# A change to a kernel

A Trainium2 kernel in raw Bass. Each change is traced through the code before it is run; then its result is given, and at the end why.

## The inputs

From the reference program:

~~~python
D_MODEL = 1024
BATCH = 1
SEQ = 512
DEPTH = 1
PLE_DIM = 256
ATTN_HEADS = 8
ATTN_KV_HEADS = 2
ATTN_HEAD_DIM = 64
ATTN_GROUPS = ATTN_HEADS // ATTN_KV_HEADS
WINDOW = 128
ATTN_BLOCK = 128
ROPE_THETA = 10000.0
DN_HEADS = 4
DN_HEAD_DIM = 128
DN_CONV = 4
DN_CHUNK = 64
D_FF = 4 * D_MODEL
EPS = 1e-6
ATTN_Q = ATTN_HEADS * ATTN_HEAD_DIM
ATTN_KV = ATTN_KV_HEADS * ATTN_HEAD_DIM
DN_W = DN_HEADS * DN_HEAD_DIM
MIX_WIDTH = ATTN_Q + DN_W
SPLIT_SIZES = (ATTN_Q, ATTN_KV, ATTN_KV, DN_W, DN_W, DN_W, DN_W, DN_HEADS, DN_HEADS)
D_IN = sum(SPLIT_SIZES)
CONV_CH = 3 * DN_W
RET_HEADS = 4
RET_DK = 128
RET_DV = 256
RET_CHUNK = 128
DIFF_HEADS = 4
DIFF_DK = 128
DIFF_DV = 256
Q_BLOCK = 128
N_GROUPS = 4
EXPERTS_PER_GROUP = 8
N_EXPERTS = 32
TOP_K = 2
D_EXPERT = 512
MOE_BLOCK = 128
RET_QK = 512
RET_V = 1024
DIFF_QK = 1024
DIFF_V = 1024
IN_OFFSETS = (512, 1024, 2048, 3072, 4096, 5120, 6144, 7168)
D_IN_2 = 8192
_drawn_inputs = setup_inputs
def setup_inputs(seed=0):
    out = dict(first_inputs(seed))
    for name, value in second_inputs(seed + 1).items():
        if name != "x":
            out[name + "_2"] = value
    return out
def setup_inputs(seed=0):
    import zlib
    import numpy as np
    out = dict(_drawn_inputs(seed))
    spreads = {}
    factors = {'sinks': 4.029,
     'norm_ple': 12.241,
     'lam_k2_2': 2.759,
     'diff_norm_2': 3.633,
     'b_router_expert_2': 3.697,
     'norm_final_2': 8.466,
     'b_router_group_2': 3.398}
    for name, (base, spread) in spreads.items():
        noise = np.random.default_rng([zlib.crc32(name.encode()), seed]).standard_normal(out[name].shape)
        drawn = base * np.exp(spread * noise) if base else spread * noise
        out[name] = __import__('jax').numpy.asarray(drawn.astype(out[name].dtype))
    for name, factor in factors.items():
        out[name] = (out[name] * factor).astype(out[name].dtype)
    return out
~~~

## The kernel

This version passes the check below. Parts that the changes do not touch are left out, as marked.

~~~python
from contextlib import ExitStack
import numpy as np
import concourse.bass as bass
from concourse import mybir
F32 = mybir.dt.float32
F32R = mybir.dt.float32r
I32 = mybir.dt.int32
ALU = mybir.AluOpType
ACT = mybir.ActivationFunctionType
AX = mybir.AxisListType.X
P = 128
D = 1024
T = 512
KT = D // P
TT = T // P
EPS = 1e-6
NEG = -1e30
AH, AKV, AHD = 8, 2, 64
GH = 4
W_AQ, W_AK, W_AV, W_DQ, W_DK, W_DV, W_DZ, W_DB = 0, 512, 640, 768, 1280, 1792, 2304, 2816
LEVELS = 7
RH = 4
# ... lines 23 to 28 left out
RAW, PAIR = 3, 2
# ... lines 30 to 37 left out
        d, half = m % width, width // 2
        r[m - d + (d + half) % width, m] = -1.0 if d < half else 1.0
    return r
def const_attn():
    half = AHD // 2
# ... lines 43 to 47 left out
    for g in range(AKV):
# ... lines 49 to 67 left out
def const_mix2():
# ... lines 69 to 74 left out
    for h in range(RH):
# ... lines 76 to 84 left out
    def at(self, name, unit=0):
        return self.sem, unit * len(self.names) + self.names.index(name) + 1
def build(nc, IN, out):
    ctx = ExitStack()
    with ctx:
# ... lines 90 to 103 left out
        def place(name, at, shape, dtype=F32):
# ... lines 105 to 110 left out
        o_wlo = o_whi + PAIR * CHUNK
        o_h = o_wlo + PAIR * CHUNK
# ... lines 113 to 118 left out
        whi = place("whi", o_whi, [P, PAIR, CHUNK], F32R)
        wlo = place("wlo", o_wlo, [P, PAIR, CHUNK], F32R)
        hT = place("hT", o_h, [P, KT, T])
        xhi = place("xhi", o_xhi, [P, KT, T], F32R)
        xlo = place("xlo", o_xlo, [P, KT, T], F32R)
        yhi = place("yhi", o_yhi, [P, KT, T], F32R)
        ylo = place("ylo", o_ylo, [P, KT, T], F32R)
# ... lines 126 to 140 left out
        ps = ctx.enter_context(nc.psum_tensor("ps", [P, 8, T], F32))
        raw_full = [sem(f"raw_full{s}") for s in range(RAW)]
        split_hi, split_done, chunk_used = sem("split_hi"), sem("split_done"), sem("chunk_used")
        chunks, used, unit_chunks = [], [], []
# ... lines 145 to 150 left out
        def unit(w, c0, cols=T, rows=(4, 4), done=None, on=None):
            u, at, mine = len(unit_chunks), 0, []
            if done is None:
                where = on if on is not None else 1 - unit_side[-1] if unit_side else 0
# ... lines 155 to 166 left out
            unit_chunks.append(mine)
            return u
        def load_chunk(sp, n):
            if n >= RAW:
                sp.wait_ge(split_done, n - RAW + 1)
# ... lines 172 to 174 left out
        def split_chunk(pool, n):
            _, rows, cols = chunks[n]
            w, r, s = rows * cols, n % RAW, n % PAIR
            pool.wait_ge(raw_full[r], 16 * (n // RAW + 1))
            if n >= PAIR:
                pool.wait_ge(*used[n - PAIR])
            nc.gpsimd.tensor_scalar(whi[:, s, 0:w], raw[:, r, 0:w], 1.0, 1.0, ALU.mult, ALU.mult).then_inc(split_hi, 1)
            pool.wait_ge(split_hi, n + 1)
            nc.gpsimd.tensor_tensor(wlo[:, s, 0:w], raw[:, r, 0:w], whi[:, s, 0:w].bitcast(F32),
                                    ALU.subtract).then_inc(split_done, 1)
        def chunk_high(act, n):
            _, rows, cols = chunks[n]
            w, r, s = rows * cols, n % RAW, n % PAIR
            act.wait_ge(raw_full[r], 16 * (n // RAW + 1))
            if n >= PAIR:
                act.wait_ge(*used[n - PAIR])
            nc.scalar.activation(whi[:, s, 0:w], raw[:, r, 0:w], ACT.Copy).then_inc(split_hi, 1)
        def chunk_low(dve, n):
            _, rows, cols = chunks[n]
            w, r, s = rows * cols, n % RAW, n % PAIR
            dve.wait_ge(split_hi, n + 1)
            nc.vector.tensor_tensor(wlo[:, s, 0:w], raw[:, r, 0:w], whi[:, s, 0:w].bitcast(F32), ALU.subtract).then_inc(split_done, 1)
        def three(o, lh, ll, rh, rl, start, stop):
            nc.tensor.matmul(o, lh, rh, start=start, stop=False)
            nc.tensor.matmul(o, lh, rl, start=False, stop=False)
            return nc.tensor.matmul(o, ll, rh, start=False, stop=stop)
        lin_full, lin_free = sem("lin_full"), [sem("lin_free0"), sem("lin_free1")]
# ... lines 202 to 208 stand in the diff
            k0 = 0
            for i, n in enumerate(mine):
                _, rows, cols = chunks[n]
                if only is not None and i != only:
                    k0 += rows
                    continue
                pe.wait_ge(split_done, n + 1)
                wh = whi[:, n % PAIR, 0:rows * cols].rearrange("p (k n) -> p k n", n=cols)
                wl = wlo[:, n % PAIR, 0:rows * cols].rearrange("p (k n) -> p k n", n=cols)
                for m in range(4):
                    c = slice(m * P, m * P + P)
                    if k0 == 0 and nth(u) >= 1:
                        pe.wait_ge(lin_free[side(u)], 4 * nth(u) - 3 + m)
                    if k0 == 0 and free is not None and m in free:
                        pe.wait_ge(*free[m])
                    for k in range(rows):
                        kk = k0 + k
                        if ready is not None and m == 0 and ready[1] + kk >= 0:
                            pe.wait_ge(ready[0], ready[1] + kk + 1)
                        if feature_major:
                            last = three(bank(u, m), wh[:, k, c], wl[:, k, c], hi[:, kk, :],
                                         lo[:, kk, :], kk == 0, kk == total - 1)
                        else:
                            last = three(bank(u, m), hi[:, kk, c], lo[:, kk, c], wh[:, k, :],
# ... lines 233 to 240 stand in the diff
                    between()
                k0 += rows
        def linear_tile(pe, u, a, m):
            hi, lo = a
            n, = unit_chunks[u]
            c = slice(m * P, m * P + P)
            if nth(u) >= 1:
                pe.wait_ge(lin_free[side(u)], 4 * nth(u) - 3 + m)
            if m == 0:
                pe.wait_ge(split_done, n + 1)
            wh = whi[:, n % PAIR, 0:CHUNK].rearrange("p (k n) -> p k n", n=T)
            wl = wlo[:, n % PAIR, 0:CHUNK].rearrange("p (k n) -> p k n", n=T)
            for k in range(4):
                last = three(bank(u, m), wh[:, k, c], wl[:, k, c], hi[:, k, :], lo[:, k, :], k == 0, k == 3)
            last.then_inc(lin_full, 1)
# ... lines 256 to 260 left out
        unit_chunks.pop()
        kv_chunks = (len(chunks) - 2, len(chunks) - 1)
        U_dz = unit(w_in, W_DZ, on=0)
# ... lines 264 to 291 left out
        U_dif, U_gd, gd_chunks = [], [], []
        gd_full, gd_out = sem("gd_full"), sem("gd_out")
        S_DIF = 1 - unit_side[-1]
        for half in range(2):
            us = [unit(w2, w + T * half, on=on) for w, on in ((W_FQ, S_DIF), (W_FK, 1 - S_DIF), (W_FV, S_DIF))]
            U_dif.append((us, len(chunks)))
            unit(w2, W_GD + T * half, done=(gd_full, 4 * half + 4))
            gd_chunks.append(unit_chunks.pop())
        U_do, do_at = [], len(chunks)
        for i in range(2):
            unit_side.append(1 - S_DIF if i == 0 else S_DIF)
            unit_nth.append(unit_side[:-1].count(unit_side[-1]))
            U_do.append(len(unit_chunks))
            unit_chunks.append([do_at + i, do_at + 2 + i])
        for part in range(2):
            for i in range(2):
                at = part * 4 * P
                chunks.append((IN["w_diff_o_2"][0][at:at + 4 * P, T * i:T * i + T].rearrange("(k p) n -> p k n", p=P), 4, T))
                if part == 0:
                    n_first[0] += 1
                    used.append((chunk_used, n_first[0]))
                else:
# ... lines 314 to 319 stand in the diff
                load_chunk(sp, issued[0])
                issued[0] += 1
        def stream_split(pool, upto_chunk):
            while done_split[0] < min(upto_chunk + PAIR, len(chunks)):
                split_chunk(pool, done_split[0])
                done_split[0] += 1
        nrm_sq, nrm_add, nrm_sum, nrm_t, nrm_hi = (sem(n) for n in ("nrm_sq", "nrm_add", "nrm_sum", "nrm_t", "nrm_hi"))
        norm_sq = place("norm_sq", o_arena + 13312, [P, 2, T])
        norm_acc = place("norm_acc", o_arena + 13312 + 2 * T, [P, T])
        norm_r = place("norm_r", o_arena + 15624, [P, T])
        norm_x = place("norm_x", o_arena + 15624 + T, [P, 2, T])
        nrm_log, nrm_root = sem("nrm_log"), sem("nrm_root")
        n_split = [0]
        def squares(act, i, ready, tiles=range(KT), by=None):
            for k in tiles:
                act.wait_ge(*ready(k))
                if k >= 2:
                    act.wait_ge(nrm_add, 6 * i - 6 + max(k - 2, 1))
                nc.scalar.activation(norm_sq[:, k % 2, :], hT[:, k, :], ACT.Square,
                                     scale=D ** -0.5 if by is None else by[:, k:k + 1]).then_inc(nrm_sq, 1)
# ... lines 340 to 355 left out
        def scale_tiles(dve, gain, shift=None, halfway=None):
            at = 8 * n_split[0]
            n_split[0] += 1
            def low(k):
                dve.wait_ge(nrm_hi, at + k + 1)
                hi = xhi[:, k, :].bitcast(F32)
                if shift is None:
                    ins = nc.vector.tensor_tensor(xlo[:, k, :], norm_x[:, k % 2, :], hi, ALU.subtract)
                else:
                    ins = nc.vector.scalar_tensor_tensor(xlo[:, k, :], norm_x[:, k % 2, :], shift[:, k:k + 1], hi,
                                                         ALU.add, ALU.subtract)
                ins.then_inc(x_ready, 1)
            for k in range(KT):
                if k == 5 and halfway is not None:
# ... lines 370 to 377 left out
        def high_tiles(act, j, shift=None):
            for k in range(KT):
                act.wait_ge(nrm_t, 8 * j + k + 1)
                if shift is None:
                    ins = nc.scalar.activation(xhi[:, k, :], norm_x[:, k % 2, :], ACT.Copy)
                else:
                    ins = nc.scalar.activation(xhi[:, k, :], norm_x[:, k % 2, :], ACT.Identity, bias=shift[:, k:k + 1])
# ... lines 385 to 404 left out
        qT = place("qT", o_arena, [P, TT, T])
        k_raw = place("k_raw", o_arena + 2048, [P, T])
        v_tok = place("v_tok", o_arena + 2560, [P, TT + 1, AKV, AHD + 1])
# ... lines 408 to 418 left out
        kT = place("kT", o_at, [P, AKV, P + T])
# ... lines 420 to 435 left out
        AU = [(n, g) for n in range(TT) for g in range(AKV)]
# ... lines 437 to 447 left out
        def rope(dve, t, plain, turned, dst):
            dve.wait_ge(rope_pe, t + 1)
            if t >= 2:
                dve.wait_ge(rope_done, t - 1)
            nc.vector.tensor_tensor(rope_c[:, t % 2, :], plain, cos1, ALU.mult).then_inc(rope_mul, 1)
            nc.vector.tensor_tensor(rope_s[:, t % 2, :], turned, sin1, ALU.mult).then_inc(rope_mul, 1)
            dve.wait_ge(rope_mul, 2 * t + 2)
            nc.vector.tensor_tensor(dst, rope_c[:, t % 2, :], rope_s[:, t % 2, :], ALU.add).then_inc(rope_done, 1)
# ... lines 456 to 460 left out
        def quad(name, at, dtype=F32):
# ... lines 462 to 495 left out
        def residual_tile(dve, u, r, m, norm=None, gain=None):
            dve.wait_ge(lin_full, 4 * u + m + 1)
            if gain is None:
# ... lines 499 to 503 left out
            if norm is not None and r >= 2:
# ... lines 505 to 555 left out
        mlp_first = unit_chunks[mlp_units[0]][0] + PAIR
# ... lines 557 to 573 left out
        def mod_out(dve, full, c0, n, at, scaled=None):
            dve.wait_ge(mod_full, full)
            nc.vector.tensor_tensor(mod[:, c0:c0 + n], at, vec[:, v_bada + c0:v_bada + c0 + n], ALU.add).then_inc(mod_done, 1)
            if scaled is not None:
# ... lines 578 to 590 left out
        LAST = mlp_units[-2:]
        C_PLE = unit_chunks[U_proj[0]] + unit_chunks[U_gate[0]] + unit_chunks[U_proj[1]] + unit_chunks[U_gate[1]]
# ... lines 593 to 599 left out
        rq, rk = place("rq", o_ret, [P, RH, T]), place("rk", o_ret + 2048, [P, RH, T])
# ... lines 601 to 632 left out
        with phase() as block:
            @block.sync
            def _(sp):
# ... lines 636 to 658 left out
                stream_in(sp, unit_chunks[LAST[0]][0])
                sp.wait_ge(ada_done, ADA)
                sp.dma_start(mod_hold, ada_acc[:, 3 * D:]).then_inc(mod_kept, 16)
                sp.dma_start(p_tok[:], IN["p"][0, 0].rearrange("(t p) n -> p t n", p=P)).then_inc(p_in, 16)
                stream_in(sp, ple_end)
                sp.wait_ge(ple_mul, KT)
                sp.dma_start(c_rot[:], IN["k_mix2"][:, 0:2 * P]).then_inc(rot_in, 16)
                sp.dma_start(inv_freq[:], IN["k_mix2"][:, 2 * P + RH * T:2 * P + RH * T + 8]).then_inc(rot_in, 16)
                sp.dma_start(pos_i[:], IN["positions_2"][0].partition_broadcast(P)).then_inc(pos_in, 16)
                stream_in(sp, ret_proj_end)
            @block.gpsimd
            def _(pool):
                nc.gpsimd.memset(small[:, 0:1], EPS)
                nc.gpsimd.memset(small[:, 1:2], 0.0)
                nc.gpsimd.memset(eps2_col, EPS * EPS).then_inc(eps_set, 1)
                for n in range(PAIR):
                    pool.wait_ge(raw_full[n % RAW], 16)
# ... lines 676 to 681 stand in the diff
                nc.gpsimd.memset(inv_t[:], 0.0).then_inc(zeroed, 1)
                pool.wait_ge(scan_new, 1)
                stream_split(pool, PHASE["wo"])
                done_split[0] = ple_end + 2
                stream_split(pool, ret_proj_end)
            @block.tensor
            def _(pe):
                pe.wait_ge(consts_in, 16)
                for t in range(TT):
                    pe.wait_ge(x_in[t], 16)
                    for k in range(KT):
                        last = nc.tensor.transpose(ps[:, k, t * P:t * P + P], x_tok[:, t, k * P:k * P + P], ident)
                        if t == TT - 1:
                            last.then_inc(turned, 1)
                pe.wait_ge(vecs_in, 16 * (len(vec_parts) + 1))
# ... lines 697 to 708 left out
                for i, u in enumerate(U_dn):
                    linear(pe, u, (xhi, xlo), ready=(x_ready, 0) if i == 0 else None)
                linear(pe, U_aq, (xhi, xlo))
                pe.wait_ge(ba_split, 2)
                pe.wait_ge(lin_free[side(U_dn[2])], 4 * (nth(U_dn[2]) + 1))
                for kk in range(KT):
                    last = three(ps[0:8, 3, :], wba_hi[:, kk, :], wba_lo[:, kk, :], xhi[:, kk, :], xlo[:, kk, :],
# ... lines 716 to 724 left out
                for half, n in enumerate(kv_chunks):
                    pe.wait_ge(split_done, n + 1)
                    wh = whi[:, n % PAIR, 0:4 * 2 * P].rearrange("p (k n) -> p k n", k=4)
                    wl = wlo[:, n % PAIR, 0:4 * 2 * P].rearrange("p (k n) -> p k n", k=4)
                    for k in range(4):
                        kk = 4 * half + k
                        last = three(ps[:, 2, :], wh[:, k, 0:P], wl[:, k, 0:P], xhi[:, kk, :], xlo[:, kk, :],
# ... lines 732 to 735 left out
                    for t in range(TT):
# ... lines 737 to 739 left out
                        for k in range(4):
                            kk = 4 * half + k
                            last = three(ps[:, 4 + t, 0:P], xhi[:, kk, c], xlo[:, kk, c], wh[:, k, P:2 * P],
# ... lines 743 to 747 left out
                    if not half:
                        last.then_inc(chunk_used, 1)
                        pe.wait_ge(ba_copied, 1)
                        for t in range(TT):
                            last = nc.tensor.transpose(ps[:, 3, 8 * t:8 * t + 8], ba_row[:, t * P:t * P + P], ident[0:8, 0:8])
                        last.then_inc(kv_full, 1)
                        sums(2)
                def swaps():
                    pe.wait_ge(attn_c, 16)
                    for t in range(TT):
                        pe.wait_ge(kv_out, t + 3)
                        nc.tensor.matmul(ps[:, 4 + t, :], swap1, qT[:, t, :], start=True, stop=True).then_inc(rope_pe, 1)
                def swap_key(g):
                    pe.wait_ge(rope_mul, 4 * g + 4)
                    nc.tensor.matmul(ps[:, 5 + 2 * g, :], dup[:, 2 * g, :], k_raw[:], start=True, stop=True)
# ... lines 763 to 770 stand in the diff
                        pe.wait_ge(*soft.at("mask", i - 2))
                    else:
                        pe.wait_ge(lin_free[side(U_dz)], 4 * nth(U_dz) + 2 * i + 2)
                    for j in range(4):
                        h = 4 * g + j
                        r = slice(AHD * (h % 2), AHD * (h % 2) + AHD)
                        last = nc.tensor.matmul(ps[:, 2 * (i % 2) + h % 2, 2 * P * (j // 2):2 * P * (j // 2) + 2 * P],
                                                qT[r, h // 2, n * P:n * P + P], kT[r, g, n * P:n * P + 2 * P],
                                                start=True, stop=True)
                    last.then_inc(score_pe, 1)
                def turn_out(i):
                    pe.wait_ge(*out_dve.at("norm", i))
                    if i >= 1:
                        pe.wait_ge(att_lo, i)
                    for a in range(2):
                        last = nc.tensor.transpose(att_turned(i)[:, a], att_o[:, i % 2, 2 * a:2 * a + 2, :].rearrange("p j n -> p (j n)"), ident)
                    last.then_inc(out_turn, 1)
                pe.wait_ge(key_pad, 1)
                pe.wait_ge(rope_done, TT + AKV)
# ... lines 790 to 865 left out
                def attention_tile(i, m):
# ... lines 867 to 869 left out
                    linear_tile(pe, U_wa[i], (xhi, xlo), m)
# ... lines 871 to 945 left out
                for m in range(2, 4):
                    linear_tile(pe, U_wa[1], (xhi, xlo), m)
                pe.wait_ge(mix_ready, TT)
                late_in = (xhi[:, 4:8, :], xlo[:, 4:8, :])
                linear(pe, U_wo[0], late_in)
                linear(pe, U_wo[1], late_in)
# ... lines 952 to 967 left out
                for quarter, (ups, downs) in enumerate(U_mlp):
                    for i, u in enumerate(ups):
                        if quarter == 0 and i == 0:
                            linear(pe, u, (yhi, ylo), ready=(gain_ready, 0), between=square_sums)
                        else:
                            if quarter == 0:
                                pe.wait_ge(nrm_log, 2)
                            linear(pe, u, (yhi, ylo))
                    for i, u in enumerate(downs):
                        linear(pe, u, (xhi, xlo), ready=(mlp_ready, 8 * quarter) if i == 0 else None,
                               between=turn_p if u == LAST[1] else None)
                for i in range(2):
# ... lines 980 to 983 left out
                    linear(pe, U_proj[i], (p_hi, p_lo))
                    linear(pe, U_gate[i], (yhi, ylo), ready=(ple_ready, 0) if i == 0 else None,
                           between=gate_sums if i == 0 else None)
# ... lines 987 to 994 left out
                linear(pe, U_rq, (xhi, xlo), ready=(x_ready, 8))
                pe.wait_ge(rot_in, 32)
                pe.wait_ge(mod_done, 2)
                linear(pe, U_rk, (xhi, xlo), between=lambda: rotary(pe, U_rq, rq))
                linear(pe, U_rv[0], (xhi, xlo), feature_major=False, between=lambda: rotary(pe, U_rk, rk))
# ... lines 1000 to 1002 left out
                linear(pe, U_rv[1], (xhi, xlo), feature_major=False, between=residual_sums)
            @block.scalar
            def _(act):
# ... lines 1006 to 1040 left out
                        nc.scalar.activation(delta_in[:, r, :], delta_in[:, r, :], ACT.Silu).then_inc(lin_free[side(u)], 1)
                        if 1 <= r <= 8:
                            square(r - 1)
                for m in range(4):
                    act.wait_ge(lin_full, 4 * U_aq + m + 1)
                    nc.scalar.activation(qT[:, m, :], bank(U_aq, m), ACT.Copy).then_inc(lin_free[side(U_aq)], 1)
                for r in range(0, 8, 2):
                    act.wait_ge(l2_sum, r + 2)
                    nc.scalar.activation(l2_t[:, r:r + 2, :], ps[:, 0:2, :], ACT.Ln, bias=eps_col).then_inc(l2_inv, 1)
                for half in (0, 4):
                    act.wait_ge(l2_inv, 4)
                    nc.scalar.activation(l2_t[:, half:half + 4, :], l2_t[:, half:half + 4, :], ACT.Exp,
                                         scale=-0.5).then_inc(l2_inv, 1)
                act.wait_ge(gate_dve, 3)
                nc.scalar.activation(gate_t[:, 3], gate_t[:, 2], ACT.Exp).then_inc(gate_act, 1)
                nc.scalar.activation(a_log[:], a_log[:], ACT.Exp).then_inc(gate_act, 1)
# ... lines 1057 to 1062 stand in the diff
                def exps(i):
                    v = att_v[:, i % 2]
                    act.wait_ge(*soft.at("shift", i))
                    nc.scalar.activation(att_s[:, i % 2], att_s[:, i % 2], ACT.Exp).then_inc(soft_act.sem, 1)
                    act.wait_ge(*soft.at("gap", i))
                    nc.scalar.activation(v[:, 8:12], v[:, 4:8], ACT.Exp).then_inc(soft_act.sem, 1)
                def high(i):
                    act.wait_ge(out_turn, i + 1)
                    nc.scalar.activation(att_slot(xhi, i), att_turned(i), ACT.Copy).then_inc(att_hi, 1)
                exps(0)
                for i in range(len(AU)):
                    for half in range(2):
                        act.wait_ge(turn_pe, 2 * i + half + 1)
                        if i >= 2:
                            act.wait_ge(value_pe, i - 1)
# ... lines 1078 to 1114 left out
                def head_high(c):
                    act.wait_ge(dn_gate, c + 1)
                    nc.scalar.activation(chunk_of(xhi[:, 4:8, :], c), dn_o[:, c % 2], ACT.Copy).then_inc(dn_hi, 1)
# ... lines 1118 to 1133 left out
                def ple_high(k):
                    act.wait_ge(mlp_added, 24 + k + 1)
                    nc.scalar.activation(yhi[:, k, :], hT[:, k, :], ACT.Identity, scale=vec[:, v_ple + k:v_ple + k + 1]).then_inc(ple_hi, 1)
                    squares(act, 2, lambda k: (mlp_added, 24 + k + 1), [k])
                done = residual_done(U_wo)
                for k in range(KT):
                    act.wait_ge(*done(k))
                    nc.scalar.activation(yhi[:, k, :], hT[:, k, :], ACT.Identity, scale=vec[:, v_mlp + k:v_mlp + k + 1]).then_inc(gain_hi, 1)
# ... lines 1142 to 1147 left out
                for i, u in enumerate(mlp_units):
                    quarter, up = i // 4, i % 4
                    chunk_high(act, mlp_first + 2 * i)
# ... lines 1151 to 1155 left out
                    for m in range(4):
                        ada_load(act, 4 * i + m + 2)
                        if up < 2:
# ... lines 1159 to 1165 left out
                            nc.scalar.activation(xhi[:, 4 * up + m, :], mlp_r[:, n % 4, :], ACT.Square).then_inc(mlp_hi, 1)
                            n += 1
                        if i >= 14:
                            if i == 15 and m == 3:
                                chunk_high(act, C_PLE[1])
                            ple_high(4 * (i - 14) + m)
                    if i < 15:
                        chunk_high(act, mlp_first + 2 * i + 1)
                for i in range(2):
# ... lines 1175 to 1179 left out
                    chunk_high(act, C_PLE[2 + 3 * i])
                    if i == 0:
                        chunk_high(act, C_PLE[3])
# ... lines 1183 to 1191 left out
                    else:
                        chunk_high(act, ple_end)
                    for m in range(4):
                        if i == 0 and m == 3:
                            chunk_high(act, C_PLE[4])
# ... lines 1197 to 1203 left out
                chunk_high(act, ple_end + 1)
# ... lines 1205 to 1216 left out
            def _(dve):
# ... lines 1218 to 1223 left out
                chunk_low(dve, 0)
# ... lines 1225 to 1228 left out
                scale_tiles(dve, vec[:, v_mix:v_mix + KT], halfway=lambda: chunk_low(dve, 1))
# ... lines 1230 to 1252 left out
                dve.wait_ge(kv_full, 2)
                nc.vector.tensor_copy(ba_tok[:], ps[:, 3, 0:32].rearrange("p (t n) -> p t n", n=8)).then_inc(kv_out, 1)
                dve.wait_ge(ab_in, 32)
                dve.wait_ge(kv_out, 1)
                x, pos, neg = gate_t[:, 0], gate_t[:, 1], gate_t[:, 2]
                def own(n, ins):
                    ins.then_inc(gate_dve, 1)
                    dve.wait_ge(gate_dve, n)
                own(1, nc.vector.tensor_tensor(x.rearrange("p (t h) -> p t h", h=GH), ba_tok[:, :, GH:8],
                                               dt_bias[:].unsqueeze(1).to_broadcast([P, TT, GH]), ALU.add))
                own(2, nc.vector.tensor_scalar(pos, x, 0.0, None, ALU.max))
                own(3, nc.vector.scalar_tensor_tensor(neg, pos, -2.0, x, ALU.mult, ALU.add))
                dve.wait_ge(kv_full, 3)
                nc.vector.tensor_copy(k_raw[:], ps[:, 2, :]).then_inc(kv_out, 1)
                for t in range(TT):
# ... lines 1268 to 1287 stand in the diff
                def shifted(i):
                    n, g = AU[i]
                    s = att_s[:, i % 2]
                    row_max, gap, esink, total, den, inv = columns(i)
                    dve.wait_ge(score_pe, i + 1)
                    if i >= 2:
                        dve.wait_ge(turn_pe, 2 * i - 2)
                    for par in range(2):
                        src = ps[:, 2 * (i % 2) + par, :].rearrange("p (a n) -> p a n", n=2 * P)
                        dst = s.rearrange("p (a b) n -> p b a n", b=2)[:, par]
                        ins = nc.vector.scalar_tensor_tensor(dst, src, AHD ** -0.5,
                                                             windows[:, min(n, 1)].unsqueeze(1).to_broadcast([P, 2, 2 * P]),
                                                             ALU.mult, ALU.add)
                    ins.then_inc(soft.sem, 1)
                    dve.wait_ge(*soft.at("mask", i))
                    nc.vector.tensor_reduce(row_max, s, AX, ALU.max).then_inc(soft.sem, 1)
# ... lines 1304 to 1320 left out
                def low(i):
                    dve.wait_ge(att_hi, i + 1)
                    nc.vector.tensor_tensor(att_slot(xlo, i), att_turned(i), att_slot(xhi, i).bitcast(F32),
# ... lines 1324 to 1412 left out
                def head_low(c):
                    dve.wait_ge(dn_hi, c + 1)
                    nc.vector.tensor_tensor(chunk_of(xlo[:, 4:8, :], c), dn_o[:, c % 2], chunk_of(xhi[:, 4:8, :], c).bitcast(F32),
# ... lines 1416 to 1440 left out
                def ple_low(k):
                    dve.wait_ge(ple_hi, k + 1)
                    nc.vector.scalar_tensor_tensor(ylo[:, k, :], hT[:, k, :], vec[:, v_ple + k:v_ple + k + 1], yhi[:, k, :].bitcast(F32),
# ... lines 1444 to 1446 left out
                def gain_low(k):
                    dve.wait_ge(gain_hi, k + 1)
                    nc.vector.scalar_tensor_tensor(ylo[:, k, :], hT[:, k, :], vec[:, v_mlp + k:v_mlp + k + 1], yhi[:, k, :].bitcast(F32),
# ... lines 1450 to 1458 left out
                dve.wait_ge(split_done, mlp_first)
                n = 0
                for i, u in enumerate(mlp_units):
                    quarter, up = i // 4, i % 4
                    chunk_low(dve, mlp_first + 2 * i)
# ... lines 1464 to 1475 left out
                    for m in range(4):
                        if up < 2:
# ... lines 1478 to 1484 left out
                            nc.vector.tensor_tensor(xlo[:, 4 * up + m, :], mlp_s[:, n % 4, :],
                                                    xhi[:, 4 * up + m, :].bitcast(F32), ALU.subtract).then_inc(mlp_ready, 1)
                            n += 1
                        else:
                            k = 4 * (up - 2) + m
                            scaled_residual(dve, u, k, m)
                            if k == KT - 1 and quarter == 3:
                                chunk_low(dve, C_PLE[1])
# ... lines 1493 to 1495 left out
                    if i < len(mlp_units) - 1:
                        chunk_low(dve, mlp_first + 2 * i + 1)
                ple_low(KT - 1)
                for i in range(2):
                    chunk_low(dve, C_PLE[2 + 3 * i])
                    if i == 0:
                        chunk_low(dve, C_PLE[3])
                        dve.wait_ge(nrm_root, 3)
                    else:
                        chunk_low(dve, ple_end)
                    for m in range(4):
                        if i == 0 and m == 3:
                            chunk_low(dve, C_PLE[4])
# ... lines 1509 to 1520 left out
                chunk_low(dve, ple_end + 1)
# ... lines 1522 to 1561 left out
        def rows_blank(sp, blocks, src=None):
            for i in blocks:
                sp.dma_start(y_rows[i * P:i * P + P, :], (hT if src is None else src)[:, 0:D // T, :].rearrange("p k n -> p (k n)")).then_inc(y_blank, 16)
        ret_score, ret_mask, ret_value, ret_copy, ret_sq = (late(n) for n in ("ret_score", "ret_mask", "ret_value", "ret_copy", "ret_sq"))
        ret_sum, ret_ms, ret_inv, ret_norm = (late(n) for n in ("ret_sum", "ret_ms", "ret_inv", "ret_norm"))
        with phase() as block:
            @block.sync
            def _(sp):
                for h in range(RH):
# ... lines 1571 to 1577 left out
            def _(pe):
# ... lines 1579 to 1585 left out
                for h in range(RH):
# ... lines 1587 to 1594 left out
                    if h + 1 < RH:
# ... lines 1596 to 1603 left out
            def _(dve):
                for h in range(RH):
# ... lines 1606 to 1613 left out
            def _(act):
                for h in range(RH):
# ... lines 1616 to 1645 left out
        dif = Steps(late("dif_dve"), "inv", "lam", "a0", "a")
        dif_exp, dif_copy = sem("dif_exp"), sem("dif_copy")
        dif_out = Steps(late("dif_out"), "copy", "square", "ms")
        dif_inv, dif_norm, dif_hi, dif_lo = (sem(n) for n in ("dif_inv", "dif_norm", "dif_hi", "dif_lo"))
# ... lines 1650 to 1652 left out
        def dif_norm_dve(dve, half):
            dve.wait_ge(dif_inv, 2 * half + 2)
            for n in range(4):
# ... lines 1656 to 1661 left out
                nc.vector.tensor_tensor(ylo[:, g, :], dif_q[:, n % 2, :], yhi[:, g, :].bitcast(F32),
                                        ALU.subtract).then_inc(dif_lo, 1)
        def dif_norm_act(act, half):
# ... lines 1665 to 1668 left out
            for n in range(4):
                g = 4 * half + n
                act.wait_ge(dif_norm, g + 1)
                nc.scalar.activation(yhi[:, g, :], dif_q[:, n % 2, :], ACT.Copy).then_inc(dif_hi, 1)
# ... lines 1673 to 1688 left out
        with phase() as block:
            @block.sync
            def _(sp):
                sp.dma_start(h_hold, hT[:].rearrange("p k n -> p (k n)")).then_inc(h_kept, 16)
                stream_in(sp, ret_end)
                for half in range(2):
                    stream_in(sp, U_dif[half][1])
                    rows_blank(sp, range(7 + 16 * half, 23 + 16 * half), xhi.bitcast(F32))
                stream_in(sp, out_end)
                sp.wait_ge(dif_value, RH)
                sp.wait_ge(mod_kept, 16)
                sp.dma_start(mod_ffn[:], mod_hold[:, 0:2 * D]).then_inc(mod_in, 16)
                sp.dma_start(w_r[:, :, 0:NG], IN["w_router_group_2"][0].rearrange("(k p) n -> p k n", p=P)).then_inc(router_in, 16)
                sp.dma_start(w_r[:, :, NG:], IN["w_router_expert_2"][0].rearrange("(k p) n -> p k n", p=P)).then_inc(router_in, 16)
                sp.dma_start(b_r[:, 0:NG], IN["b_router_group_2"][0:1, :].partition_broadcast(P)).then_inc(router_in, 16)
                sp.dma_start(b_r[:, NG:], IN["b_router_expert_2"][0:1, :].partition_broadcast(P)).then_inc(router_in, 16)
                sp.wait_ge(mrg_mul, KT)
                sp.wait_ge(*unit_free(U_do[1], 3))
# ... lines 1707 to 1712 stand in the diff
                def gate_piece(half, m, part):
                    n = gd_chunks[half][part]
                    pe.wait_ge(split_done, n + 1)
                    if part == 0:
                        if m < 2:
                            pe.wait_ge(*unit_free(U_dif[half][0][2], 0 if m == 0 else 2))
                        else:
                            pe.wait_ge(gd_out, 4 * half + (1 if m == 2 else 3))
                    wh = whi[:, n % PAIR, :].rearrange("p (k n) -> p k n", n=T)
                    wl = wlo[:, n % PAIR, :].rearrange("p (k n) -> p k n", n=T)
                    c = slice(m * P, m * P + P)
                    for k in range(4):
                        kk = 4 * part + k
                        last = three(ps[:, gate_bank(m), :], wh[:, k, c], wl[:, k, c], xhi[:, kk, :], xlo[:, kk, :], kk == 0, kk == KT - 1)
                    if part == 1:
# ... lines 1728 to 1730 left out
                def attention(half):
                    i0, h0 = 8 * half, 2 * half
                    v_unit = U_dif[half][0][2]
# ... lines 1734 to 1741 left out
                    def turn(j):
                        i, n = i0 + j, dif_units[j][1]
                        pe.wait_ge(*dif.at("a", i))
# ... lines 1745 to 1771 left out
                    for j, (hl, n) in enumerate(dif_units):
# ... lines 1773 to 1779 left out
                        if n == TT - 1:
                            values(j)
                            if hl == 0:
                                gate_piece(half, 2, 1)
                                value_sums(h0)
                def value_sums(h):
                    pe.wait_ge(*dif_out.at("square", h))
                    for e in range(2):
                        last = nc.tensor.matmul(ps[:, VALUE, :], ones, dif_q[:, e, :], start=e == 0, stop=e == 1)
                    last.then_inc(dif_sum, 1)
                linear(pe, U_rg[0], (xhi, xlo))
                linear(pe, U_rg[1], (xhi, xlo))
                for i in range(2):
                    linear(pe, U_gr[i], (xhi, xlo))
                    linear(pe, U_ro[i], (yhi, ylo), ready=(y_ready, 0) if i == 0 else None)
                for half in range(2):
                    U_f = U_dif[half][0]
                    if half == 0:
                        linear(pe, U_f[0], (xhi, xlo))
                        b = 4 * (1 - side(U_f[0]))
                        pe.wait_ge(lam_dve, 1)
                        pe.wait_ge(lin_free[side(U_f[1])], 4 * nth(U_f[1]) - 3)
# ... lines 1802 to 1813 stand in the diff
                linear(pe, U_do[1], (yhi, ylo), only=1)
                linear(pe, U_out[0], (xhi, xlo), ready=(mrg_ready, 0))
                linear(pe, U_out[1], (xhi, xlo))
                pe.wait_ge(*residual_done(U_out)(3))
                pe.wait_ge(mod_in, 16)
                a = 4 * side(U_out[0])
                mod_sums(pe, mod_ffn, 0, 4, a + 1)
                mean_squares(pe, 5, a)
                mod_sums(pe, mod_ffn, 4, 12, a + 1).then_inc(mod_full, 1)
            @block.scalar
            def _(act):
                def gate_out(half, m):
                    act.wait_ge(gd_full, 4 * half + m + 1)
                    if half == 0 and m == 0:
                        act.wait_ge(h_kept, 16)
                        act.wait_ge(y_blank, 16 * 7)
# ... lines 1830 to 1868 left out
                for n in range(KT):
# ... lines 1870 to 1875 left out
                    nc.scalar.activation(yhi[:, n, :], gate_f[:, n % 2, :], ACT.Copy).then_inc(rg_hi, 1)
# ... lines 1877 to 1881 left out
                for half in range(2):
                    U_f = U_dif[half][0]
                    if half:
                        dif_norm_act(act, 0)
                    rotary_act(act, U_f[0], fq)
                    rotary_act(act, U_f[1], fk)
                    tokens_out(act, U_f[2], fv)
# ... lines 1889 to 1895 left out
                for n in range(KT):
                    act.wait_ge(*unit_free(U_do[n // 4], n % 4))
                    nc.scalar.activation(xhi[:, n, :], merged[:, n, :], ACT.Copy).then_inc(mrg_hi, 1)
# ... lines 1899 to 1901 left out
            def _(dve):
                def attention(half):
# ... lines 1904 to 1916 left out
                    for j, (hl, n) in enumerate(dif_units):
# ... lines 1918 to 1922 left out
                        nc.vector.reciprocal(v[:, 6:8], v[:, 4:6]).then_inc(dif.sem, 1)
                        dve.wait_ge(*dif.at("inv", i))
                        nc.vector.tensor_tensor(v[:, 7:8], v[:, 7:8], lam_col, ALU.mult).then_inc(dif.sem, 1)
                        nc.vector.tensor_scalar(dif_p[:, i % 2, 0, 0:w], dif_p[:, i % 2, 0, 0:w], v[:, 6:7], None,
                                                ALU.mult).then_inc(dif.sem, 1)
                        dve.wait_ge(*dif.at("a0", i))
                        nc.vector.scalar_tensor_tensor(dif_p[:, i % 2, 0, 0:w], dif_p[:, i % 2, 1, 0:w], v[:, 7:8],
                                                       dif_p[:, i % 2, 0, 0:w], ALU.mult, ALU.add).then_inc(dif.sem, 1)
                dve.wait_ge(ret_inv, 2)
                for h in range(RH):
                    nc.vector.tensor_tensor(ret_o[:, 2 * h:2 * h + 2, :], ret_o[:, 2 * h:2 * h + 2, :],
                                            rq[:, h, :].unsqueeze(1).to_broadcast([P, 2, T]), ALU.mult).then_inc(ret_norm, 1)
                for n in range(KT):
# ... lines 1936 to 1942 left out
                    nc.vector.tensor_tensor(ylo[:, n, :], gate_f[:, n % 2, :], yhi[:, n, :].bitcast(F32),
# ... lines 1944 to 1957 left out
                for half in range(2):
                    U_f = U_dif[half][0]
                    if half:
                        dif_norm_dve(dve, 0)
                    rotary_dve(dve, U_f[0], fq, 8 + 8 * half)
                    rotary_dve(dve, U_f[1], fk, 12 + 8 * half)
                    attention(half)
                dif_norm_dve(dve, 1)
                def merge(n):
                    u, m = U_do[n // 4], n % 4
# ... lines 1968 to 1972 left out
                def merged_low(n):
                    dve.wait_ge(mrg_hi, n + 1)
                    nc.vector.tensor_tensor(xlo[:, n, :], merged[:, n, :], xhi[:, n, :].bitcast(F32), ALU.subtract).then_inc(mrg_ready, 1)
# ... lines 1976 to 2054 left out
        def load_expert(sp, e, c, s):
# ... lines 2056 to 2060 left out
            w = IN[name][0][first:first + 1, rows_of, :] if first is not None else IN[name][0][bass.ds(e, 1), rows_of, :]
            sp.dma_start(m_raw[s][:], w.rearrange("e (p k) n -> p (e k n)", p=P)).then_inc(m_in[s], 16)
        with phase() as block:
# ... lines 2064 to 2208 left out
            def _(pe):
# ... lines 2210 to 2250 left out
                for d in range(2 * KT):
# ... lines 2252 to 2256 left out
                    for t in range(TT):
                        if f == 0:
                            pe.wait_ge(member_two, TT * half + t + 1)
                        for src in (hm_hi, hm_lo):
                            last = nc.tensor.matmul(ps[:, SPREAD[d % 7], :], src[:, t, f * P:f * P + P], member[:, t, half * T:half * T + T],
                                                    start=t == 0 and src is hm_hi, stop=t == TT - 1 and src is hm_lo)
# ... lines 2263 to 2576 left out
~~~

## The check

Each version is built for the chip and then run in the instruction-level simulator with its race detector on. The run must end, and the outputs must be finite and agree with the reference within bounds. A version can fail by a data race, a semaphore race, a deadlock, NaN or inf, wrong values, a read of memory that it has not written, or a refusal by the build. The simulator fills memory that was never written with NaN and refuses most reads of bytes that still belong to an earlier tile.

## Change 1, to the kernel above

~~~diff
--- before.py
+++ after.py
@@ -202,7 +202,7 @@
         x_ready = sem("x_ready")
         def bank(u, m):
             return ps[:, 4 * side(u) + m, :]
-        def linear(pe, u, a, feature_major=True, ready=None, between=None, inside=None, only=None, free=None):
+        def linear(pe, u, a, feature_major=True, ready=None, between=None, inside=(), only=None, free=None):
             hi, lo = a
             mine = unit_chunks[u]
             total = sum(chunks[n][1] for n in mine)
@@ -233,8 +233,9 @@
                                          wl[:, k, :], kk == 0, kk == total - 1)
                     if n == mine[-1]:
                         last.then_inc(lin_full, 1)
-                    if inside is not None and inside[0] == (k0, m):
-                        inside[1]()
+                    for at, what in inside:
+                        if at == (k0, m):
+                            what()
                 if n != mine[-1]:
                     last.then_inc(chunk_used, 1)
                 if k0 == 0 and between is not None:
@@ -314,6 +315,7 @@
                     used.append((lin_full, 4 * (U_do[i] + 1)))
         U_out = [unit(IN["w_out_2"][0], c) for c in (0, T)]
         out_end = len(chunks)
+        Z_CHUNK = unit_chunks[U_dz][1]
         issued, done_split = [0], [0]
         def stream_in(sp, upto_chunk):
             while issued[0] < min(upto_chunk + RAW, len(chunks)):
@@ -676,6 +678,9 @@
                     nc.gpsimd.tensor_scalar(whi[:, n, :], raw[:, n % RAW, :], 1.0, 1.0, ALU.mult, ALU.mult).then_inc(split_hi, 1)
                 done_split[0] = PAIR
                 pool.wait_ge(split_done, PAIR)
+                stream_split(pool, Z_CHUNK - PAIR)
+                done_split[0] = Z_CHUNK + 1
+                pool.wait_ge(split_done, Z_CHUNK + 1)
                 stream_split(pool, PHASE["win"])
                 pool.wait_ge(value_pe, len(AU))
                 nc.gpsimd.memset(inv_a[:], 0.0).then_inc(zeroed, 1)
@@ -763,8 +768,8 @@
                     nc.tensor.matmul(ps[:, 4 + 2 * g, :], dup[:, 2 * g + 1, :], k_raw[:], start=True, stop=True).then_inc(rope_pe, 1)
                 pe.wait_ge(kv_out, 2)
                 pe.wait_ge(l2_inv, 4)
-                linear(pe, U_dz, (xhi, xlo), between=swaps, inside=((4, 1), lambda: swap_key(0)))
-                swap_key(1)
+                swaps()
+                linear(pe, U_dz, (xhi, xlo), inside=[((0, 1), lambda: swap_key(0)), ((0, 2), lambda: swap_key(1))])
                 def scores(i):
                     n, g = AU[i]
                     if i >= 2:
@@ -1057,6 +1062,8 @@
                 nc.scalar.activation(gate_t[:, 5], ba_tok[:, :, 0:GH], ACT.Exp, scale=-1.0).then_inc(gate_act, 1)
                 act.wait_ge(gate_act, 1)
                 nc.scalar.activation(gate_t[:, 4], gate_t[:, 3], ACT.Ln, bias=ones[:, 0:1]).then_inc(gate_act, 1)
+                act.wait_ge(split_done, Z_CHUNK)
+                chunk_high(act, Z_CHUNK)
                 for m in range(4):
                     act.wait_ge(lin_full, 4 * U_dz + m + 1)
                     nc.scalar.activation(delta_in[:, 12 + m, :], bank(U_dz, m), ACT.Silu).then_inc(lin_free[side(U_dz)], 1)
@@ -1268,20 +1275,26 @@
                     dve.wait_ge(kv_full, t + 4)
                     nc.vector.tensor_copy(v_tok[:, t + 1, :, 0:AHD], ps[:, 4 + t, 0:P].rearrange("p (g n) -> p g n", n=AHD)).then_inc(kv_out, 1)
                 nc.vector.memset(kT[:, :, 0:P], 0.0).then_inc(key_pad, 1)
-                for r in range(8):
+                def normed(r):
                     dve.wait_ge(l2_inv, 5 + r // 4)
                     nc.vector.scalar_tensor_tensor(delta_in[:, r, :], delta_in[:, r, :], P ** -0.5 if r < 4 else 1.0, l2_t[:, r, :],
                                                    ALU.mult, ALU.mult).then_inc(l2_done, 1)
+                def rope_key(g):
+                    rope(dve, TT + g, ps[:, 5 + 2 * g, :], ps[:, 4 + 2 * g, :], kT[:, g, P:P + T])
+                for t in range(TT):
+                    rope(dve, t, qT[:, t, :], ps[:, 4 + t, :], qT[:, t, :])
+                rope_key(0)
+                chunk_low(dve, Z_CHUNK)
+                normed(0)
+                rope_key(1)
+                for r in range(1, 8):
+                    normed(r)
                 dve.wait_ge(gate_act, 4)
                 own(4, nc.vector.tensor_tensor(pos, pos, gate_t[:, 4], ALU.add))
                 own(5, nc.vector.scalar_tensor_tensor(step[:], pos.rearrange("p (t h) -> p t h", h=GH), -1.0,
                                                       a_log[:].unsqueeze(1).to_broadcast([P, TT, GH]), ALU.mult, ALU.mult))
                 own(6, nc.vector.tensor_scalar(gate_t[:, 5], gate_t[:, 5], 1.0, None, ALU.add))
                 own(7, nc.vector.reciprocal(beta[:], gate_t[:, 5].rearrange("p (t h) -> p t h", h=GH)))
-                for t in range(TT):
-                    rope(dve, t, qT[:, t, :], ps[:, 4 + t, :], qT[:, t, :])
-                for g in range(AKV):
-                    rope(dve, TT + g, ps[:, 5 + 2 * g, :], ps[:, 4 + 2 * g, :], kT[:, g, P:P + T])
                 dve.wait_ge(sink_in, 16)
                 def columns(i):
                     return (att_v[:, i % 2, 4 * q:4 * q + 4] for q in range(6))
@@ -1707,6 +1720,9 @@
                 sp.dma_start(hT[:].rearrange("p k n -> p (k n)"), h_hold).then_inc(h_back, 16)
             @block.gpsimd
             def _(pool):
+                for half in range(2):
+                    stream_split(pool, U_dif[half][1])
+                    pool.wait_ge(*dif.at("a", 8 * half + 7))
                 stream_split(pool, out_end)
             @block.tensor
             def _(pe):
@@ -1802,12 +1818,12 @@
                         nc.tensor.matmul(ps[:, b, 0:2], ones, lam_t[:, 0:2], start=True, stop=True).then_inc(lam_pe, 1)
                         pe.wait_ge(lam_act, 1)
                     else:
-                        linear(pe, U_f[0], (xhi, xlo), inside=((0, 0), lambda: value_sums(1)),
+                        linear(pe, U_f[0], (xhi, xlo), inside=[((0, 0), lambda: value_sums(1))],
                                free={0: (gd_out, 4), 1: (dif_copy, 8), 2: dif_out.at("ms", 1), 3: dif_out.at("ms", 1)})
                     linear(pe, U_f[1], (xhi, xlo), between=lambda: rotary(pe, U_f[0], fq))
                     linear(pe, U_f[2], (xhi, xlo), feature_major=False, between=lambda: rotary(pe, U_f[1], fk))
                     attention(half)
-                linear(pe, U_do[0], (yhi, ylo), ready=(dif_lo, 0), inside=((0, 0), lambda: value_sums(RH - 1)), only=0)
+                linear(pe, U_do[0], (yhi, ylo), ready=(dif_lo, 0), inside=[((0, 0), lambda: value_sums(RH - 1))], only=0)
                 linear(pe, U_do[1], (yhi, ylo), only=0,
                        free={0: (gd_out, 8), 1: (dif_copy, 16), 2: dif_out.at("ms", RH - 1), 3: dif_out.at("ms", RH - 1)})
                 linear(pe, U_do[0], (yhi, ylo), ready=(dif_lo, 0), only=1)
~~~

### Trace

1. Hunks in order.
 - `linear`: `inside` becomes a sequence of (position, callback) pairs.
 - `Z_CHUNK = unit_chunks[U_dz][1]`, the second chunk of the dz unit (Z below).
 - Pool, first phase: splits chunks below Z, skips Z, waits `split_done`, goes on. Touches `whi`, `wlo`, `split_hi`, `split_done`.
 - PE: `swaps()` moves before `linear(U_dz)`, and both `swap_key` calls move inside the first chunk. Touches banks 0 to 7, `rope_pe`, `rope_mul`.
 - Act: `chunk_high(act, Z_CHUNK)` before the dz Silu.
 - DVE: ropes move ahead of the norm multiplies and gate steps; `chunk_low(dve, Z_CHUNK)` is added.
 - Pool, differential phase: two waits on `dif`.
 - Two `inside` calls are wrapped in lists.

2. `linear`. The default `()` makes the loop empty. The test `at == (k0, m)` runs before `k0 += rows`, so k0 is 0 throughout the first chunk and (0,1) and (0,2) each match once. A local named `at` hides nothing used in `linear`. All three printed callers pass a list of pairs. Closed.

3. Pool count. `stream_split(pool, Z_CHUNK - PAIR)` runs while `done_split < Z`, because PAIR is added back. It starts at 2, so its trips are chunks 2 to Z-1. Chunks 0 and 1 get their highs on Pool and their lows on DVE. After the last trip `split_hi` = `split_done` = Z. `done_split` then becomes Z+1 and Pool waits for `split_done` Z+1. Exactly one chunk, Z, is left out.

4. Chunk Z: can an increment be misattributed? Act waits `split_done` Z, so every earlier high and low is complete. Its Copy raises `split_hi` to Z+1. `chunk_low` waits `split_hi` Z+1 and raises `split_done` to Z+1. Pool's next split starts only after that. Increments from three engines thus form a chain, and no wait can be met by a different one.

5. Slots of chunk Z. Act waits `raw_full[r]` and `*used[n - PAIR]`; Z-2 is the second kv chunk, since `kv_chunks` are the two chunks just before dz. DVE's `wlo` write comes after Act's high, so it inherits both waits. SP reloads the raw slot only after `split_done`. The rows are (4, 4) at 512 columns, so w = 2048. ACT reads and writes SBUF here, and the DVE subtract is the form used for other chunks. Closed.

6. Does chunk Z form a cycle? Act's preceding work needs `l2_sum`, `gate_dve` 3 and `gate_act` 1; own(1) to own(3) come before the moved DVE block. `split_done` Z needs Pool's split of Z-1, which waits for the use of Z-3, the first kv chunk, signalled by `chunk_used` after that half. The use of Z-2 comes from PE's second kv half, which precedes `swaps()`. The exact `used` entry for it is in left-out lines. Neither printed dependency needs dz to have run. Closed on the printed lines.

7. `swaps()` placed earlier: is qT written? PE has waited `l2_inv` 4. Act issued the qT copies before the four Ln instructions that raise `l2_inv`. The Trainium skill gives ScalarE a strict FIFO queue. The held data also pass through U_aq's `lin_free`, whose bank reuse wait for the v products would fall in lines 732 to 739, left out. What is printed: the old `linear(U_dz)` waits only on `side(U_dz)`, placed by `on=0`, while the alternation U_dn 0, 1, 0 would put U_aq on side 1. So the old swaps most likely drew no qT ordering from `linear`, and the move removes none.

8. Banks of `swaps()`. It writes banks 4 to 7, where the v products stood. Trip t waits `kv_out` t+3; increments are 1 for ba_tok, 2 for k_raw, 3 to 6 for v_tok t = 0 to 3. So each bank has been read. dz uses banks 0 to 3 on side 0; banks 0 and 1 are released by `l2_inv` 4, 2 by `kv_out` 2 and 3 by `kv_out` 1, all waits preceding it.

9. Key swaps. `swap_key(0)` waits `rope_mul` 4: rope 0 and rope 1, two increments each, have read banks 4 and 5, the banks it writes. `swap_key(1)` waits 8: rope 2 and 3 have read 6 and 7. `k_raw` was released by `kv_out` 2. These writes fall between complete inner k loops, in other banks than the open dz sums 0 to 3. The Trainium skill confines a `first_mm` clear to its own bank, so the dz partial sums survive. Closed.

10. Walk the possible PE/DVE cycle. PE: four swaps raise `rope_pe` to 4, then dz m = 0, 1, which needs `split_done` Z. DVE: ropes 0 to 3 reach `rope_mul` 8. PE's `swap_key(0)` gives `rope_pe` 5; `rope_key(0)` proceeds. DVE then waits for Act's high of Z, which does not wait on DVE's later work. PE's `swap_key(1)` already has `rope_mul` 8, so it does not need `chunk_low`. `rope_key(1)` waits `rope_pe` 6 and finishes. PE's second chunk waits `split_done` Z+1, raised before `normed(0)`. No cycle. The two rope slots remain guarded by `rope_done` t-1: rope 4 waits 3, rope 5 waits 4.

11. Reordered DVE work. `normed` covers r = 0 to 7 once, in order, with the same `l2_inv` waits 5 and 6. `own` 4 to 7 keep their sequence and `gate_act` 4. Scores still wait for all six `rope_done`. Could `rope_c` or `rope_s` overlap `l2_t`, now read after the ropes? Could SP hold the `attn_c` load until `l2_done` or until dz's first chunk is used? Both placements and the SP lines 636 to 658 are left out, so this stays open as a risk, with no printed evidence for a fault.

12. Differential phase. `U_dif[half][1]` is the first gd chunk. The split runs below that index plus 2, so both gd chunks are split before Pool waits. The gate pieces of that half therefore have their operands, and `attention(half)` needs no later chunk. The awaited steps are i = 7 and 15, values 32 and 64 of the four-name `Steps`; j runs over 2 heads times 4 blocks. DVE reaches both, and Pool then resumes in order. SP may block on later loads, but its next blanking rows come after stream points gated by already split chunks. The first gd split waits on chunks of `U_f[2]`, run before attention. Closed.

13. Weighing. Counts, banks and handoffs agree. The riskiest new access is DVE's write of `wlo` for chunk Z from another engine than its neighbours; `dve.wait_ge(split_hi, n + 1)` together with Pool's `split_done` Z+1 wait closes it. What remains is unseen aliasing or an SP wait around the earlier ropes. The forecast is a pass.

Verdict before the run: it passes the check (chance of passing: 75 in 100).

### Result

The version passed the check. It also gave the right result on a Trainium2 chip.

## Why change 1 passed

A near version failed with a semaphore race:

~~~text
SemaphoreRace: Activation (I-4598) increments semaphore 103:split_hi from 11 to 12 and is not ordered after Pool (I-367)'s wait for it >= 11, which can be met by Pool (I-365) (incremented it to 11) and also by this update: on hardware the wait may pass after either.
~~~

From that version to this one:

~~~diff
--- before.py
+++ after.py
@@ -1063,4 +1063,5 @@
                 act.wait_ge(gate_act, 1)
                 nc.scalar.activation(gate_t[:, 4], gate_t[:, 3], ACT.Ln, bias=ones[:, 0:1]).then_inc(gate_act, 1)
+                act.wait_ge(split_done, Z_CHUNK)
                 chunk_high(act, Z_CHUNK)
                 for m in range(4):
~~~

The riskiest spot is the handoff on `split_hi`, which Scalar, until now its raiser only for later chunks, now raises in the middle of Pool's run of chunks. Chunks run: three delta units (0 to 5), `U_aq` (6, 7), kv (8, 9), dz (10, 11), so `Z_CHUNK` is 11.

For chunk 10, Pool raises `split_hi` to 11, waits for 11 with `pool.wait_ge(split_hi, n + 1)`, then does the subtract that raises `split_done` to 11. Scalar's `chunk_high` of chunk 11 raises `split_hi` to 12. Its own waits, `raw_full` and `used`, say nothing of Pool's progress on chunk 10.

The near version lacked `act.wait_ge(split_done, Z_CHUNK)`. Its message fits: Activation's increment "from 11 to 12" was ordered neither after Pool's wait for 11 nor after Pool's increment to 11, so either increment could meet that wait and the subtract could start before Pool's own high half was written. With the line, Scalar waits for `split_done` 11, raised only after Pool has passed that wait. The other side is closed by `pool.wait_ge(split_done, Z_CHUNK + 1)`, which holds Pool's next split until `chunk_low` has finished.

The rule, that an increment able to meet another's wait must be ordered after that wait or after the increments it counted, fits the message; the ordering comes from the code.

The trace in hindsight. The forecast was right. Step 4 decided it: "Act waits `split_done` Z" is exactly the line whose absence made the near version fail, and with Z = 11 its values become 11 and 12, as in the message.

Step 13 ranked the `wlo` write as riskiest; the near run shows that the shared `split_hi` count was the sharper risk, already closed in step 4. Step 6 left the `used` entry to unseen lines, step 7 guessed the side of `U_aq`, and step 11 left aliasing of the rope buffers and the loads open. The pass, with the right result on the chip, shows no fault from these; it does not show which unseen line orders them.

To carry over. When one chunk of a counted stream moves to another engine, check that the new engine's increment comes after the old engine's last wait on that semaphore or after the increments which that wait counted, and that the old engine's next increment comes after the new engine's work.
